# A change to a kernel

A Trainium2 kernel in Tile for eight cores. Each change is traced through the code before it is run; then its result is given, and at the end why.

## The inputs

From the reference program:

~~~python
D_MODEL = 1024
BATCH = 1
SEQ = 1024
DEPTH = 2
CTX_LEN = 256
GRID_W = 64
NA_HEADS = 4
NA_HEAD_DIM = 64
NA_WIN_ROWS = 8
NA_WIN_COLS = 16
NA_QBLOCK_COLS = 16
NA_KBLOCK_COLS = 32
MLA_HEADS = 4
MLA_NOPE_DIM = 64
MLA_ROPE_DIM = 32
MLA_V_DIM = 64
MLA_Q_RANK = 256
MLA_KV_RANK = 128
MLA_QBLOCK = 128
CM_GROUPS = 4
CM_GROUP_DIM = 64
CM_CHUNK = 128
SC_WIDTH = 256
SC_TAPS = 3
NA_WIDTH = NA_HEADS * NA_HEAD_DIM
MLA_WIDTH = MLA_HEADS * MLA_V_DIM
CM_WIDTH = CM_GROUPS * CM_GROUP_DIM
D_MIX = NA_WIDTH + MLA_WIDTH + CM_WIDTH + SC_WIDTH
IN_SIZES = (NA_WIDTH, NA_WIDTH, NA_WIDTH, NA_WIDTH,
            MLA_Q_RANK, MLA_KV_RANK, MLA_ROPE_DIM, MLA_WIDTH,
            CM_WIDTH, CM_WIDTH, CM_WIDTH,
            SC_WIDTH, SC_WIDTH, SC_WIDTH, SC_WIDTH)
D_IN = sum(IN_SIZES)
IN_SPLIT_POINTS = tuple(int(s) for s in np.cumsum(IN_SIZES)[:-1])
ROPE_BASE = 10000.0
NORM_EPS = 1e-6
NEG_INF = -1e9
kernel_name = "hybrid_headgroup_diffusion_block"
def setup_float32(seed: int = 0) -> dict:
    key = jax.random.key(0)
    ks = jax.random.split(key, 24)
    f32 = jnp.float32
    def nrm(k, shape, scale):
        return jax.random.normal(k, shape, f32) * scale
    return {
        "x": nrm(ks[0], (BATCH, SEQ, D_MODEL), 1.0),
        "c": nrm(ks[1], (BATCH, D_MODEL), 1.0),
        "ctx": nrm(ks[2], (BATCH, CTX_LEN, D_MODEL), 1.0),
        "c_ctx": nrm(ks[3], (D_MODEL,), 1.0),
        "norm_g": 1.0 + nrm(ks[4], (DEPTH, D_MODEL), 0.02),
        "w_mod": nrm(ks[5], (DEPTH, D_MODEL, 3 * D_MODEL), 0.5 * D_MODEL ** -0.5),
        "b_mod": nrm(ks[6], (DEPTH, 3 * D_MODEL), 0.01),
        "w_in": nrm(ks[7], (DEPTH, D_MODEL, D_IN), D_MODEL ** -0.5),
        "na_rpb": nrm(ks[8], (DEPTH, NA_HEADS, 2 * NA_WIN_ROWS - 1, 2 * NA_WIN_COLS - 1), 0.1),
        "mla_qn_g": 1.0 + nrm(ks[9], (DEPTH, MLA_Q_RANK), 0.02),
        "mla_w_uq": nrm(ks[10], (DEPTH, MLA_Q_RANK, MLA_HEADS * (MLA_NOPE_DIM + MLA_ROPE_DIM)), MLA_Q_RANK ** -0.5),
        "mla_kvn_g": 1.0 + nrm(ks[11], (DEPTH, MLA_KV_RANK), 0.02),
        "mla_w_ukv": nrm(ks[12], (DEPTH, MLA_KV_RANK, MLA_HEADS * (MLA_NOPE_DIM + MLA_V_DIM)), MLA_KV_RANK ** -0.5),
        "cm_ln_g": 1.0 + nrm(ks[13], (DEPTH, CM_WIDTH), 0.02),
        "cm_w_s": nrm(ks[14], (DEPTH, CM_GROUPS, CM_CHUNK, CM_CHUNK), CM_CHUNK ** -0.5),
        "cm_b_s": 1.0 + nrm(ks[15], (DEPTH, CM_GROUPS, CM_CHUNK), 0.02),
        "sc_w": nrm(ks[16], (DEPTH, SC_TAPS, SC_WIDTH), SC_TAPS ** -0.5),
        "w_out": nrm(ks[17], (DEPTH, D_MIX, D_MODEL), D_MIX ** -0.5),
        "final_g": 1.0 + nrm(ks[18], (D_MODEL,), 0.02),
    }
def setup_float32(seed=0):
    import zlib
    import numpy as np
    out = dict(_drawn_inputs(seed))
    spreads = {}
    factors = {'ctx': 4.721,
     'norm_g': 6.786,
     'b_mod': 5.656,
     'na_rpb': 64.0,
     'mla_qn_g': 45.49,
     'mla_w_uq': 4.696,
     'mla_kvn_g': 49.529,
     'cm_ln_g': 64.0,
     'cm_b_s': 64.0,
     'final_g': 8.28}
    for name, (base, spread) in spreads.items():
        noise = np.random.default_rng([zlib.crc32(name.encode()), seed]).standard_normal(out[name].shape)
        drawn = base * np.exp(spread * noise) if base else spread * noise
        out[name] = jnp.asarray(drawn.astype(out[name].dtype))
    for name, factor in factors.items():
        out[name] = (out[name] * factor).astype(out[name].dtype)
    return out
def setup_inputs():
    return {k: jnp.asarray(v).astype(jnp.bfloat16) for k, v in setup_float32(0).items()}
~~~

## The kernel

This version passes the check below. Parts that the changes do not touch are left out, as marked.

~~~python
import numpy as np
import ml_dtypes
import concourse.bass as bass
from concourse import mybir
from concourse.expressions import smin, smax
from concourse.kernels.custom_comms.mesh import tile_mesh_allgather_device
BF = mybir.dt.bfloat16
F16 = mybir.dt.float16
F32 = mybir.dt.float32
AF = mybir.ActivationFunctionType
ALU = mybir.AluOpType
AX = mybir.AxisListType
ALL = ("core_a", "core_b", "hbm")
GROUPS = [list(range(8))]
EPS = 1e-6
MLA_SCALE = 96 ** -0.5
C_AQ, C_AK, C_AV, C_AG, C_CQ, C_KV, C_BG, C_CU, C_CV, C_CG, C_DB, C_DC, C_DH, C_DG = (
    0, 256, 512, 768, 1024, 1280, 1440, 1696, 1952, 2208, 2464, 2720, 2976, 3232)
W_GROUPS = [("kv", 256, 768), ("lat", 1024, 1440), ("cv", 1952, 2208), ("dch", 2720, 3232),
            ("aq", 0, 256), ("ag", 768, 1024), ("bgcu", 1440, 1952), ("cgdb", 2208, 2720), ("dg", 3232, 3488)]
GK_F = 640
O_MV, O_MC, GV_F = 0, 260, 324
O_V, O_VC, O_HZ, O_GV, GB_F = 0, 260, 324, 340, 404
def input_shard_spec():
    return {
        "x": (None, ALL, None),
        "ctx": (None, ALL, None),
        "w_mod": (None, None, ALL),
    }
def _tables():
# ... lines 31 to 38 left out
    for i in range(8):
        a = np.tile(ang[128 * i:128 * i + 128].T, (4, 1))
# ... lines 41 to 56 left out
def kernel(tc, ins, outs):
    import contextlib
    ET = mybir.EngineType
    with contextlib.ExitStack() as es:
        es.enter_context(tc.manual_schedule(engines={ET.PE, ET.Activation, ET.DVE, ET.SP}))
        _kernel(tc, ins, outs, es)
def _kernel(tc, ins, outs, es):
    nc = tc.nc
    V, S, P, T, D = nc.vector, nc.scalar, nc.gpsimd, nc.tensor, nc.sync
# ... lines 66 to 78 left out
    dp = es.enter_context(tc.tile_pool(name="dram", bufs=1, space=bass.MemoryType.DRAM))
# ... lines 80 to 82 left out
    def bank(name=None, dt=F32, shape=(128, 512)):
        if name is None:
            rot[0] += 1
            name = ("pj", "T", "X", "T")[rot[0] % 4]
        return pp.tile(list(shape), dt, name=name, bufs=nbuf[name])
    def after(a, b, sync=True):
        cl = mybir.DependencyClass.Sync if sync else mybir.DependencyClass.NoSync
        tc.add_manual_dep(a.ins, b.ins.name, mybir.DependencyInfo(cl, mybir.DependencyReason.DATA), reason="order")
        return a
    def gather(dst, src_, name):
        tile_mesh_allgather_device(tc, dst, src_, "R p f -> S p R f", replica_groups=GROUPS, stream=name)
    vc = cp.tile([16, 128], BF, name="vc")
    vs = cp.tile([64, 128], BF, name="vs")
    vs2 = cp.tile([30, 128], BF, name="vs2")
    xcin = cp.tile([128, 2, 1024], BF, name="xcin")
    x_t = xcin[:, 0, :]
    c_t = xcin[0:32, 1, :]
    idj = cp.tile([128, 256], BF, name="idj_t")
    idh = cp.tile([128, 128], F16, name="idh_t")
    S.dma_start(out=x_t, in_=ins["x"][0, :, :])
    S.dma_start(out=idj[:], in_=idj_d[:, :])
    S.dma_start(out=c_t, in_=ins["ctx"][0, :, :])
# ... lines 105 to 108 left out
    wm = [cp.tile([128, 8, 384], BF, name="wm")]
    wm_load = D.dma_start(out=wm[0][:], in_=ins["w_mod"][0, :, :].rearrange("(k p) c -> p k c", p=128))
    uq, ukv, ws, bsb, bias = [], [], [], [], []
    def load_mla(l, dep=None):
        a = cp.tile([128, 2, 384], BF, name=f"uq{l}")
        d = D.dma_start(out=a[:], in_=ins["mla_w_uq"][l, :, :].rearrange("(k p) c -> p k c", p=128))
        uq.append(a)
        if dep is not None:
            after(d, dep)
        a = cp.tile([128, 512], BF, name=f"ukv{l}")
        D.dma_start(out=a[:], in_=ins["mla_w_ukv"][l, :, :])
        ukv.append(a)
    def load_ws(l):
        a = cp.tile([128, 4, 128], BF, name=f"ws{l}")
        D.dma_start(out=a[:], in_=ins["cm_w_s"][l, :, :, :].rearrange("g i j -> i g j"))
        ws.append(a)
    S.dma_start(out=vs[0:16, :], in_=ins["norm_g"][:, :].rearrange("l (k p) -> (l k) p", p=128))
    S.dma_start(out=vs[16:64, :], in_=ins["b_mod"][:, :].rearrange("l (k p) -> (l k) p", p=128))
# ... lines 127 to 131 left out
    zrow = cp.tile([88, 64], BF, name="zrow")
    V.memset(zrow[:], 0.0)
    t2s = []
    for l in range(2):
        t2 = dp.tile([4, 22, 64], BF, name=f"t2_{l}")
        t2s.append(t2)
    cs = cp.tile([128, 2, 160], F32, name="cs")
    W = [{}, {}]
    WO = [None, None]
    recent = [wm_load]
    def chain(d):
        if len(recent) >= 2:
            after(d, recent[-2])
        recent.append(d)
    def load_w(l, names, dep=None):
        for nm in names:
            for nm_, a, b in W_GROUPS:
                if nm == nm_:
                    t = cp.tile([128, 8, b - a], BF, name=f"w_{nm}")
                    W[l][nm] = (t, a)
                    d = D.dma_start(out=t[:], in_=ins["w_in"][l, :, a:b].rearrange("(k p) c -> p k c", p=128))
                    chain(d)
                    if dep is not None:
                        after(d, dep)
    def wcol(l, nm, col, n):
        t, a = W[l][nm]
        return lambda k: t[:, k, col - a: col - a + n]
    def load_wo(l):
        WO[l] = []
        for hf in range(2):
            t = cp.tile([128, 4, 1024], BF, name=f"wo{hf}")
            chain(D.dma_start(out=t[:], in_=ins["w_out"][l, 512 * hf:512 * hf + 512, :].rearrange("(k p) c -> p k c", p=128)))
            WO[l].append(t)
    def load_bsb(l):
        a = cp.tile([128, 2, 128], BF, name=f"bsb{l}")
        for g in range(4):
            D.dma_start(out=a[64 * (g % 2):64 * (g % 2) + 64, g // 2, :],
                        in_=ins["cm_b_s"][l, g:g + 1, :].to_broadcast([64, 128]))
        bsb.append(a)
    def load_bias(l):
        flat = t2s[l][:, :, :].rearrange("h r c -> h (r c)")
        base = rel * 128 + (10 * 64 + 15 - 127)
        win = flat[:, bass.ds(base, 640)]
        s_ = bass.AP(win.tensor, win.offset, [[1, 128], [1408, 4], [1, 640]], None, win.runtime_checks, win.dep_tracking_offset)
        b_ = cp.tile([128, 4, 640], BF, name="bias")
        chain(D.dma_start(out=b_[:], in_=s_))
        bias.append(b_)
    mask = cp.tile([128, 640], BF, name="mask")
    def mask_bias(l, E):
        for h in range(4):
            E.tensor_tensor(bias[l][:, h, :], bias[l][:, h, :], mask[:], ALU.add)
    ones = cp.tile([128, 128], BF, name="ones")
    V.memset(ones[:], 1.0)
    onesf = cp.tile([128, 128], F32, name="onesf")
    V.memset(onesf[:], 1.0)
    epst = cp.tile([128, 1], F32, name="epst")
    V.memset(epst[:], EPS)
    mhalf = cp.tile([128, 4], F32, name="mhalf")
    V.memset(mhalf[:], -0.5)
    xT = cp.tile([128, 8, 160], F32, name="xT")
    vT = cp.tile([128, 110], F32, name="vT")
    modm = [cp.tile([128, 3, 2], F32, name=f"modm{l}") for l in range(2)]
    modg = [cp.tile([128, 8, 6], F32, name=f"modg{l}") for l in range(2)]
    modv = [cp.tile([128, 24, 2], F32, name=f"modv{l}") for l in range(2)]
    Am = [cp.tile([128, 8, 2], F32, name=f"Am{l}") for l in range(2)]
    uqn = [cp.tile([128, 2, 4, 64], F16, name=f"uqn{l}") for l in range(2)]
    uqp = [cp.tile([128, 2, 4, 32], F16, name=f"uqp{l}") for l in range(2)]
    uqr = [cp.tile([128, 2, 4, 32], F16, name=f"uqr{l}") for l in range(2)]
    ukn = [cp.tile([128, 4, 64], F16, name=f"ukn{l}") for l in range(2)]
    uvs = [cp.tile([128, 4, 64], F16, name=f"uvs{l}") for l in range(2)]
    wsT = [cp.tile([128, 4, 128], BF, name=f"wsT{l}") for l in range(2)]
    wkr = cp.tile([128, 8, 64], BF, name="wkr")
    qT = cp.tile([98, 4, 160], F16, name="qT")
    qn = cp.tile([66, 4, 160], F16, name="qn")
    mh = cp.tile([128, 8, 98], F16, name="mh")
    P.memset(mh[:], 0.0)
    zpad = cp.tile([128, 2, 164], F32, name="zpad")
    hzp = cp.tile([128, 10, 8], F32, name="hzp")
    P.memset(hzp[:], 0.0)
    EK = cp.tile([98, 8, GK_F], F16, name="EK")
    EN = cp.tile([66, 8, GK_F], F16, name="EN")
    KC = cp.tile([98, 4, 8, 32], F16, name="KC")
    NC = cp.tile([66, 4, 8, 32], F16, name="NC")
    EV = cp.tile([128, 8, GV_F], F16, name="EV")
    EB = cp.tile([128, 8, GB_F], F16, name="EB")
    GV = cp.tile([128, GV_F], F16, name="GV")
    GB = cp.tile([128, GB_F], F16, name="GB")
    vcm = cp.tile([128, 2, 4, 65], F16, name="vcm")
    vcx = cp.tile([128, 2, 4, 65], F16, name="vcx")
# ... lines 221 to 223 left out
    def mod_mm(l, tag):
        pm = bank(tag, F32, (128, 3, 4))
        for j in range(3):
            for k in range(8):
                T.matmul(pm[:, j, :], lhsT=wm[l][:, k, j * 128:(j + 1) * 128],
                         rhs=cm[:, k, :, :].rearrange("p v h -> p (v h)"), start=(k == 0), stop=(k == 7))
        return pm
    def mod_out(l, pm):
        r = V.tensor_reduce(modm[l][:], pm[:].rearrange("p j (v h) -> p j v h", h=2), AX.X, ALU.add)
        gather(modg[l][:], modm[l][:].rearrange("p j v -> p (j v)"), f"m{l}")
        return r
    def mod_matvec(l):
        return mod_out(l, mod_mm(l, "pj"))
    def mod_vectors(l):
        bm = vT[:, 16 + 24 * l:40 + 24 * l]
        r = V.tensor_tensor(modv[l][:], modg[l][:].rearrange("p r (j v) -> p (r j) v", v=2),
                            bm.unsqueeze(2).to_broadcast([128, 24, 2]), ALU.add)
        V.scalar_tensor_tensor(Am[l][:], modv[l][:, 8:16, :], 1.0,
                               vT[:, 8 * l:8 * l + 8].unsqueeze(2).to_broadcast([128, 8, 2]), ALU.add, ALU.mult)
        return r
# ... lines 244 to 248 left out
    for t_, r0, n in ((EK, 96, 5120), (EN, 64, 5120), (KC, 96, 1024), (NC, 64, 1024)):
        ap = t_[r0:r0 + 2]
        D.dma_start(out=ap.rearrange("p a b -> p (a b)" if n == 5120 else "p a b c -> p (a b c)"), in_=row_d[:, 0:n])
    for hf in range(2):
        tx = bank("S", BF, (128, 1024))
        for k in range(4):
            T.transpose(tx[:, k * 128:(k + 1) * 128], x_t[:, (4 * hf + k) * 128:(4 * hf + k + 1) * 128], idb)
        (S.copy if hf else V.tensor_copy)(xT[:, 4 * hf:4 * hf + 4, 0:128], tx[:, 0:512].rearrange("p (k n) -> p k n", k=4))
    txc = bank("pj", BF, (128, 8, 32))
    for k in range(8):
# ... lines 259 to 264 left out
    th = wp.tile([128, 16], F32, name="cth")
# ... lines 266 to 268 left out
    sil = wp.tile([128, 16], F32, name="csil")
    V.reciprocal(sil[:], th[:])
    V.tensor_tensor(sil[:], sil[:], cvv, ALU.mult)
    cm = cp.tile([128, 8, 2, 2], BF, name="cmov")
# ... lines 273 to 278 left out
    def square(sq, pss, k, n, eng):
        if eng == 0:
            S.activation(sq[:, k, 0:n], xT[:, k, 0:n], AF.Square)
        else:
            V.tensor_tensor(sq[:, k, 0:n], xT[:, k, 0:n], xT[:, k, 0:n], ALU.mult)
    def square_sum(sq, pss, k, n):
        T.matmul(pss[:, 0:n], lhsT=ones[:], rhs=sq[:, k, 0:n], start=(k == 0), stop=(k == 7))
    def rms_end(pss, n):
        rb = wp.tile([128, 160], F32, name="rb")
        S.activation(rb[:, 0:n], pss[:, 0:n], AF.Ln, bias=epst[:], scale=1.0 / 1024)
        S.activation(rb[:, 0:n], rb[:, 0:n], AF.Exp, scale=-0.5)
        return rb
    sq = wp.tile([128, 8, 160], BF, name="sq")
    for k in (0, 4, 1, 5, 2, 6, 3, 7):
        square(sq, None, k, 160, 1 if k < 4 else 0)
    mmi = mod_matvec(0)
    pss = bank("X")
# ... lines 296 to 315 left out
    def mid_loads(dep):
        load_w(0, ["bgcu"], dep)
    def warm(n, tag="X"):
        t_ = bank(tag)
        for _ in range(n):
            T.matmul(t_[:], lhsT=ones[:], rhs=xcin[:, 0, 0:512], start=True, stop=True)
# ... lines 322 to 340 left out
    for l in range(2):
        first = l == 0
        N = 160 if first else 128
        hT = wp.tile([128, 8, 160], F16, name="hT")
        GK = wp.tile([96, GK_F], F16, name="GK")
        GN = wp.tile([64, GK_F], F16, name="GN")
        oT = wp.tile([128, 8, 160], BF, name="oT")
        ga, gb, gc, gd = [wp.tile([128, 2, 160], F32, name=nm) for nm in ("ga", "gb", "gc", "gd")]
# ... lines 349 to 352 left out
        for a_ in range(2):
            V.tensor_scalar(wkv_[:, :, 0, a_, 0, :], wsrc[:, :, a_, 1, :], -1.0, None, ALU.mult)
            V.tensor_copy(wkv_[:, :, 0, a_, 1, :], wsrc[:, :, a_, 0, :])
        if first:
            prep(0, V)
        mod_vectors(l)
        xc = wp.tile([128, 8, 32], F32, name="xc")
        P.tensor_tensor(xc[:], xT[:, :, 128:160], rb[:, 128:160].unsqueeze(1).to_broadcast([128, 8, 32]), ALU.mult)
        P.tensor_tensor(xc[:], xc[:], Am[l][:, :, 1:2].to_broadcast([128, 8, 32]), ALU.mult)
        P.tensor_tensor(hT[:, :, 128:160], xc[:], modv[l][:, 0:8, 1:2].to_broadcast([128, 8, 32]), ALU.add)
        if first:
            for k in (0, 4, 1, 5, 2, 6, 3, 7):
                if k >= 4:
                    S.activation(hT[:, k, 0:128], xn[1][:, k - 4, :], AF.Identity, scale=Am[l][:, k, 0:1], bias=modv[l][:, k, 0:1])
                else:
                    V.tensor_scalar(hT[:, k, 0:128], xn[0][:, k, :], Am[l][:, k, 0:1], modv[l][:, k, 0:1], ALU.mult, ALU.add)
        else:
            xr = wp.tile([128, 4, 128], F32, name="xr")
            for k in range(8):
                V.scalar_tensor_tensor(xr[:, k % 4, :], xT[:, k, 0:128], Am[l][:, k, 0:1], rb[:, 0:128], ALU.mult, ALU.mult)
                S.activation(hT[:, k, 0:128], xr[:, k % 4, :], AF.Identity, bias=modv[l][:, k, 0:1])
        if not first:
            mask_bias(1, V)
        def mm(o, w, n0, n1):
            for k in range(8):
                T.matmul(o, lhsT=w(k), rhs=hT[:, k, n0:n1], start=(k == 0), stop=(k == 7))
        def feat(nm, col, n0, n1, tiles=2, where=None):
            ps = bank(where)
            n = n1 - n0
            for t in range(tiles):
                mm(ps[:, t * n:(t + 1) * n], wcol(l, nm, col + 128 * t, 128), n0, n1)
            return ps[:, 0:tiles * n].rearrange("p (t n) -> p t n", t=tiles)
        def tok(nm, col, n, c0, c1, where=None):
            ps = bank(where)
            w = wcol(l, nm, col, n)
            for k in range(8):
                T.matmul(ps[0:c1 - c0, 0:n], lhsT=hT[:, k, c0:c1], rhs=w(k), start=(k == 0), stop=(k == 7))
            return ps[0:c1 - c0, 0:n]
        pkv = bank("T")
        mm(pkv[:, 0:160], wcol(l, "lat", C_KV, 128), 0, 160)
        sqk = wp.tile([128, 160], F32, name="sqk")
        S.activation(sqk[:], pkv[:, 0:160], AF.Square, scale=128 ** -0.5)
        pcq = feat("lat", C_CQ, 0, N, where="T")
        sqc = wp.tile([128, 2, 160], BF, name="sqc")
# ... lines 397 to 402 left out
        rl = wp.tile([128, 320], F32, name="rl")
# ... lines 404 to 406 left out
        ckvT = wp.tile([128, 160], F16, name="ckvT")
        V.tensor_tensor(ckvT[:], pkv[:, 0:160], rl[:, 0:160], ALU.mult)
        r1 = wp.tile([32, 160], F32, name="r1")
        r2 = wp.tile([32, 160], F32, name="r2")
        kr = wp.tile([32, 160], F16, name="kr")
        V.tensor_tensor(r1[:], pkv[0:32, 160:320], cs[0:32, 1, :], ALU.mult)
        V.tensor_tensor(r2[:], pkv[32:64, 160:320], cs[32:64, 0, :], ALU.mult)
        GAK = GK[:].rearrange("p (h n) -> p h n", h=4)
# ... lines 415 to 427 left out
        GAN = GN[:].rearrange("p (t u n) -> p t u n", t=2, u=2)
# ... lines 429 to 433 left out
        gather(EV[:], GV[:], f"v{l}")
        if first:
            mid_loads(gni)
        cqT = wp.tile([128, 2, 160], F16, name="cqT")
# ... lines 438 to 452 left out
        q1 = wp.tile([128, 160], F32, name="q1")
        q2 = wp.tile([128, 160], F32, name="q2")
        V.tensor_tensor(q1[:, 0:N], pr_[:, 0:N], cs[:, 1, 0:N], ALU.mult)
        V.tensor_tensor(q2[:, 0:N], pr_[:, N:2 * N], cs[:, 0, 0:N], ALU.mult)
        for j in range(2):
            (S.copy if j else V.tensor_copy)(qT[0:64, 2 * j:2 * j + 2, 0:N],
                                            pq[j][0:64, 0:2 * N].rearrange("p (h n) -> p h n", h=2))
        for h in range(4):
            V.tensor_tensor(qT[64:96, h, 0:N], q1[32 * h:32 * h + 32, 0:N], q2[32 * h:32 * h + 32, 0:N], ALU.add)
        QN = qn[0:64, :, :].rearrange("p (t u) n -> p t u n", u=2)
        if first:
            mask_bias(0, P)
        else:
            qps = feat("aq", C_AQ, 0, N, where="X")
            S.mul(QN[:, :, 0, 0:N], qps[0:64, :, :], 0.125)
            S.mul(QN[:, :, 1, 0:N], qps[64:128, :, :], 0.125)
        dcp = feat("dch", C_DC, 0, N)
        dc = w2.tile([128, 2, 160], F32, name="th")
# ... lines 471 to 473 left out
        hz = GB[:, O_HZ:O_HZ + 16].bitcast(BF).rearrange("p (q t e) -> p q t e", q=2, t=2)
        if first:
            V.tensor_tensor(zpad[:, :, 131:163], dc[:, :, 128:160], dhp[:, :, 128:160], ALU.mult)
        edges = ((1, 128), (131, 162)) if first else ((1, 128),)
        for i, (e0, e1) in enumerate(edges):
            ze = zpad[:, :, e0:e1 + 1:e1 - e0]
            V.tensor_copy(hz[:, 0, :, 2 * i:2 * i + 2], ze)
            V.tensor_tensor(hz[:, 1, :, 2 * i:2 * i + 2], ze, hz[:, 0, :, 2 * i:2 * i + 2], ALU.subtract)
        S.preload_act_table_set("gelu_and_others")
        if first:
            cvc = feat("cv", C_CV, 128, 160)
            gbi = S.activation(GB[:, O_GV:O_GV + 64], cvc.rearrange("p t n -> p (t n)"), AF.Gelu)
        gather(EB[:], GB[:], f"b{l}")
        def layer_norm(gv, vn, m):
            st = w2.tile([128, 4, 6], F32, name="lnst")
            mv = w2.tile([128, 4, 2], F32, name="lnmv")
# ... lines 490 to 493 left out
            rs = w2.tile([128, 4], F32, name="lnrs")
            P.tensor_scalar(rs[0:m, :], mv[0:m, :, 1], EPS, None, ALU.add)
            P.tensor_tensor(rs[0:m, :], rs[0:m, :], mhalf[0:m, :], ALU.pow)
            def finish():
                for g in range(4):
                    V.tensor_scalar(vn[:, g * 64:(g + 1) * 64], gv[:, g * 64:(g + 1) * 64], mv[0:m, g, 0:1], rs[0:m, g:g + 1],
                                    ALU.subtract, ALU.mult)
            return finish
        def gate_mm(nm, col, where):
            ps = feat(nm, col, 0, N, where=where)
            th = w2.tile([128, 2, 160], F32, name="th")
            S.activation(th[:, :, 0:N], ps, AF.Tanh, scale=0.5)
            return ps, th
        def gate_out(dst, ps, th):
            V.scalar_tensor_tensor(dst[:, :, 0:N], th[:, :, 0:N], 1.0, ps, ALU.add, ALU.mult)
        def gate(nm, col, dst, where="X"):
            r = gate_mm(nm, col, where)
            late.append(lambda: gate_out(dst, *r))
        late = []
        def flush():
            while late:
                late.pop(0)()
        nmx = wp.tile([128, 8], F32, name="nmx")
        vn = wp.tile([128, 256], F16, name="vn")
        nmc = wp.tile([128, 4], F32, name="nmc")
        rden = wp.tile([128, 8], F32, name="rden")
        ob = wp.tile([128, 256], F16, name="ob")
        oa = wp.tile([128, 256], F16, name="oa")
        st_ = {}
        def ctx_keys(dst, Eg, n):
            for r in range(0, 8, 4):
                V.tensor_copy(dst[0:n, :, r:r + 4, :].rearrange("p h r n -> p r h n"),
                              Eg[0:n, r:r + 4, :].rearrange("p r (h c) -> p r h c", h=4)[:, :, :, 128:160])
        nmh = wp.tile([128, 8, 2], F32, name="nmh")
        def spin(o, n):
            for _ in range(n):
                T.matmul(o, lhsT=ones[:], rhs=xcin[:, 0, 0:o.shape[1]], start=True, stop=True)
        def s1(k):
            u, j = H[k]
            sp = bank("S")
            spin(sp[:], {0: 4, 3: 1}.get(k, 0))
            if u is None:
                for e in range(2):
                    h = 2 * j + e
                    T.matmul(sp[:, 256 * e:256 * e + 256].rearrange("p (r n) -> p r n", r=8), lhsT=qT[0:96, h, 0:128],
                             rhs=EK[0:96, :, h * 160 + 128:h * 160 + 160], start=True, stop=True)
            elif u[0] == 0:
                h = u[1]
                T.matmul(sp[:].rearrange("p (r n) -> p r n", r=4), lhsT=qT[0:96, h, 0:128],
                         rhs=EK[0:96, 4 * j:4 * j + 4, h * 160:h * 160 + 128], start=True, stop=True)
            else:
                h = u[1]
                q = qn[0:64, h, 0:128]
                if j == 0:
                    T.matmul(sp[:, 0:512], lhsT=jrev, rhs=bias[l][:, h, 0:512], start=True, stop=False)
                    T.matmul(sp[:, 0:512].rearrange("p (r n) -> p r n", r=4), lhsT=q,
                             rhs=EN[0:64, bass.ds(sbt, 4), h * 160:h * 160 + 128], start=False, stop=True)
                else:
                    T.matmul(sp[:, 0:128], lhsT=jrev, rhs=bias[l][:, h, 512:640], start=True, stop=False)
                    T.matmul(sp[:, 0:128], lhsT=q, rhs=EN[0:64, bass.ds(sbt + 4, 1), h * 160:h * 160 + 128].rearrange("p r n -> p (r n)"),
                             start=False, stop=True)
                    T.matmul(sp[:, 128:384].rearrange("p (r n) -> p r n", r=8), lhsT=q,
                             rhs=EN[0:64, :, h * 160 + 128:h * 160 + 160], start=True, stop=True)
            st_["s", k] = sp
        def mx(k):
            u, j = H[k]
            sp = st_["s", k]
            if u is None:
                V.tensor_reduce(nmc[:, 2 * j:2 * j + 2], sp[:].rearrange("p (h n) -> p h n", h=2), AX.X, ALU.max, negate=True)
            else:
                n = 384 if u[0] == 1 and j == 1 else 512
                V.tensor_reduce(nmh[:, 4 * u[0] + u[1], j:j + 1], sp[:, 0:n], AX.X, ALU.max, negate=True)
        def hl(b):
            x, h = b
            c0, r0 = 4 * x + h, (96, 64)[x]
            nm = nmx[:, c0:c0 + 2]
            V.tensor_tensor(nm, nmh[:, c0:c0 + 2, 0], nmh[:, c0:c0 + 2, 1], ALU.min)
            if x == 0:
                V.tensor_tensor(nm, nm, nmc[:, h:h + 2], ALU.min)
            V.tensor_scalar(mh[:, c0:c0 + 2, r0], nm, 0.0625, None, ALU.mult)
            V.scalar_tensor_tensor(mh[:, c0:c0 + 2, r0 + 1], nm, 0.0625, mh[:, c0:c0 + 2, r0], ALU.mult, ALU.subtract)
        def rt(b):
            x, h = b
            r0 = (96, 64)[x]
            pm = bank("X", F32, (128, 2, 128))
            for j in range(2):
                T.matmul(pm[0:r0 + 2, j, :], lhsT=mh[:, 4 * x + h + j, 0:r0 + 2], rhs=idh[:], start=True, stop=True)
            st_["r", b] = pm
        def rc(b):
            x, h = b
            r0 = (96, 64)[x]
            S.copy((qT, qn)[x][r0:r0 + 2, h:h + 2, 0:128], st_["r", b][r0:r0 + 2, :, :])
        CH = (((0, 4), (4, 8), (8, 10)), ((0, 4), (4, 7)))
        def s2(u, c):
            x, h = u
            b0, b1 = CH[x][c]
            sp = bank("T", F32, (128, 4, 128))
            for b in range(b0, b1):
                o = sp[:, b - b0, :]
                if x == 0:
                    k = EK[:, b, h * 160:h * 160 + 128] if b < 8 else KC[:, h, 4 * (b - 8):4 * (b - 8) + 4, :].rearrange("p r n -> p (r n)")
                    T.matmul(o, lhsT=k, rhs=qT[:, h, 0:128], start=True, stop=True)
                elif b < 5:
                    T.matmul(o, lhsT=bias[l][:, h, b * 128:(b + 1) * 128], rhs=jrev, start=True, stop=False)
                    T.matmul(o, lhsT=EN[:, bass.ds(sbt + b, 1), h * 160:h * 160 + 128].rearrange("p r n -> p (r n)"),
                             rhs=qn[:, h, 0:128], start=False, stop=True)
                else:
                    T.matmul(o, lhsT=NC[:, h, 4 * (b - 5):4 * (b - 5) + 4, :].rearrange("p r n -> p (r n)"), rhs=qn[:, h, 0:128],
                             start=True, stop=True)
            if c == 0:
                st_["p", u] = w2.tile([128, (10, 7)[x], 128], F16, name=("ptm", "ptn")[x])
            S.activation(st_["p", u][:, b0:b1, :], sp[:, 0:b1 - b0, :], AF.Exp)
        def pv_(u):
            x, h = u
            pt = st_["p", u]
            po = bank("pj")
            spin(po[:, 128:512], (1, 1, 1, 2, 2, 2, 2, 2)[U.index(u)] if first else (1, 1, 1, 2, 2, 0, 0, 0)[U.index(u)])
            n = (10, 7)[x]
            for b in range(n):
                if x == 0:
                    vv = EV[:, b, h * 65:(h + 1) * 65] if b < 8 else vcm[:, b - 8, h, :]
                else:
                    vv = (EB[:, bass.ds(sbt + b, 1), h * 65:(h + 1) * 65].rearrange("p r n -> p (r n)") if b < 5
                          else vcx[:, b - 5, h, :])
                T.matmul(po[:, 0:65], lhsT=pt[:, b, :], rhs=vv, start=(b == 0), stop=(b == n - 1))
            st_["o", u] = po
        def ev_(u):
            x, h = u
            col = 4 * x + h
            po = st_["o", u]
            V.reciprocal(rden[:, col:col + 1], po[:, 64:65])
            S.activation((ob, oa)[x][:, h * 64:(h + 1) * 64], po[:, 0:64], AF.Copy, scale=rden[:, col:col + 1])
        def fold_t(x, t):
            tt = bank("X", F16, (128, 128))
            T.transpose(tt[:], (ob, oa)[x][:, t * 128:(t + 1) * 128], idh[:])
            st_["f", x, t] = tt
        def fold_o(x, t):
            gt, kt = ((gb, 2), (ga, 0))[x]
            V.scalar_tensor_tensor(oT[:, kt + t, 0:128], st_["f", x, t][:], 0.5, gt[:, t, 0:128], ALU.mult, ALU.mult)
        def ctx_pre(Eg, off, nm):
            vcf = wp.tile([128, 2, 8, 32], F16, name="vcf")
            V.tensor_copy(vcf[:].rearrange("p t r n -> p r t n"), Eg[:, :, off:off + 64].rearrange("p r (t n) -> p r t n", t=2))
            st_["vcf", nm] = vcf
        def ctx_t(nm):
            t_ = bank("X", F16, (128, 4, 128))
            for kb in range(2):
                for t in range(2):
                    T.transpose(t_[:, 2 * kb + t, :], st_["vcf", nm][:, t, 4 * kb:4 * kb + 4, :].rearrange("p r n -> p (r n)"), idh[:])
            st_["vct", nm] = t_
        def ctx_out(dst, nm):
            S.copy(dst[:, :, :, 0:64], st_["vct", nm][:].rearrange("p (k t) (u c) -> p k (t u) c", k=2, u=2))
        def sgu_mm(vn_, rhs, n):
            ps = bank("X")
            psv = ps[:, 0:2 * n].rearrange("p (t n) -> p t n", t=2)
            for g in range(4):
                T.matmul(psv[64 * (g % 2):64 * (g % 2) + 64, g // 2, :], lhsT=vn_[:, g * 64:(g + 1) * 64], rhs=rhs[:, g, :],
                         start=True, stop=True)
            st_["sgu"] = psv
        def sgu_out(bsrc, n, n0):
            so = [w2.tile([128, 128], F32, name="so") for _ in range(2)]
            for t in range(2):
                V.scalar_tensor_tensor(so[t][:, 0:n], st_["sgu"][:, t, :], vT[:, 90 + 2 * l + t:91 + 2 * l + t], bsrc[:, t, :],
                                       ALU.mult, ALU.add)
            for t in range(2):
                V.scalar_tensor_tensor(oT[:, 4 + t, n0:n0 + n], so[t][:, 0:n], 0.5, gc[:, t, n0:n0 + n], ALU.mult, ALU.mult)
        def chunk_pre():
            st_["wsTc"] = cp.tile([128, 4, 32], BF, name="wsTc")
            V.tensor_copy(st_["wsTc"][:], wsT[0][:, :, bass.ds(dof, 32)])
            st_["bsc"] = cp.tile([128, 2, 32], BF, name="bsc")
            V.tensor_copy(st_["bsc"][:], bsb[0][:, :, bass.ds(dof, 32)])
        def chunk_gvf():
            st_["gvf"] = wp.tile([128, 2, 4, 32], F16, name="gvf")
            V.tensor_copy(st_["gvf"][:].rearrange("p t r n -> p r t n"),
                          EB[:, bass.ds(chv, 4), O_GV:O_GV + 64].rearrange("p r (t n) -> p r t n", t=2))
        def chunk_t():
            t_ = bank("X", F16, (128, 2, 128))
            for t in range(2):
                T.transpose(t_[:, t, :], st_["gvf"][:, t, :, :].rearrange("p r n -> p (r n)"), idh[:])
            st_["gvt"] = t_
        def chunk_copy():
            st_["gvc"] = wp.tile([128, 256], F32, name="gv")
            S.copy(st_["gvc"][:], st_["gvt"][:].rearrange("p t n -> p (t n)"))
        def chunk_norm():
            st_["vnc"] = wp.tile([128, 256], F16, name="vnc")
            st_["vncf"] = layer_norm(st_["gvc"][:], st_["vnc"][:], 128)
        def conv_in():
            hv = EB[:, :, O_HZ:O_HZ + 16].bitcast(BF)
            V.tensor_tensor(hzp[:, 1:9, :], hv[:, :, 0:8], hv[:, :, 8:16], ALU.add)
            hl_ = hzp[:].rearrange("p s (t e) -> p s t e", t=2)
            V.tensor_copy(zpad[:, :, 0:1], hl_[:, bass.ds(pidv, 1), :, 1:2].rearrange("p s t e -> p (s t) e"))
            V.tensor_copy(zpad[:, :, 129:130], hl_[:, bass.ds(pidv + 2, 1), :, 0:1].rearrange("p s t e -> p (s t) e"))
            if first:
                V.tensor_copy(zpad[:, :, 130:131], hl_[:, bass.ds(pidv, 1), :, 3:4].rearrange("p s t e -> p (s t) e"))
                V.tensor_copy(zpad[:, :, 163:164], hl_[:, bass.ds(pidv + 2, 1), :, 2:3].rearrange("p s t e -> p (s t) e"))
        nz = 162 if first else 128
        def cw(i):
            return vT[:, 78 + 6 * l + 2 * i:80 + 6 * l + 2 * i].unsqueeze(2).to_broadcast([128, 2, nz])
        def conv_first():
            y = wp.tile([128, 2, 162], F32, name="cy")
            z = wp.tile([128, 2, 162], F32, name="cz")
            P.tensor_tensor(y[:, :, 0:nz], zpad[:, :, 0:nz], cw(0), ALU.mult)
            for i in (1, 2):
                P.tensor_tensor(z[:, :, 0:nz], zpad[:, :, i:nz + i], cw(i), ALU.mult)
                P.tensor_tensor(y[:, :, 0:nz], y[:, :, 0:nz], z[:, :, 0:nz], ALU.add)
            st_["cy"] = y
        def conv_rest():
            y = st_["cy"]
            V.scalar_tensor_tensor(oT[:, 6:8, 0:128], y[:, :, 0:128], 0.5, gd[:, :, 0:128], ALU.mult, ALU.mult)
            if first:
                V.scalar_tensor_tensor(oT[:, 6:8, 128:160], y[:, :, 130:162], 0.5, gd[:, :, 128:160], ALU.mult, ALU.mult)
        def c_mm(br):
            sp = bank("X")
            for h in range(4):
                o = sp[32 * h:32 * h + 32, 0:256].rearrange("p (r n) -> p r n", r=8)
                if br == 0:
                    T.matmul(o, lhsT=qn[0:64, h, 128:160], rhs=EN[0:64, :, h * 160 + 128:h * 160 + 160],
                             start=True, stop=True, tile_position=(0, 32 * h))
                else:
                    T.matmul(o, lhsT=qT[0:96, h, 128:160], rhs=EK[0:96, :, h * 160 + 128:h * 160 + 160],
                             start=True, stop=True, tile_position=(0, 32 * h))
            st_["cs", br] = sp
        def c_soft(br):
            sp = st_["cs", br]
            nm = wp.tile([128, 3], F32, name=f"cnm{br}")
            V.tensor_reduce(nm[:, 0:1], sp[:, 0:256], AX.X, ALU.max, negate=True)
            pr = wp.tile([128, 256], F16, name=f"prc{br}")
            S.activation(pr[:], sp[:, 0:256], AF.Exp, bias=nm[:, 0:1], accum_out=nm[:, 1:2])
            st_["c", br] = pr, nm
        def c_norm(br):
            pr, nm = st_["c", br]
            V.reciprocal(nm[:, 2:3], nm[:, 1:2])
            V.tensor_scalar(pr[:], pr[:], nm[:, 2:3], None, ALU.mult)
        def c_t(br):
            tt = bank("X", F16, (128, 2, 128))
            for b in range(2):
                T.transpose(tt[:, b, :], st_["c", br][0][:, b * 128:(b + 1) * 128], idh[:])
            st_["ct", br] = tt
        def c_tc(br):
            pt = wp.tile([128, 2, 128], F16, name=f"ptc{br}")
            V.tensor_copy(pt[:], st_["ct", br][:])
            st_["cp", br] = pt
        def c_pv(br):
            vx = (vcx, vcm)[br]
            po = bank("X")
            for h in range(4):
                for kb in range(2):
                    T.matmul(po[0:32, h * 64:(h + 1) * 64], lhsT=st_["cp", br][:, kb, 32 * h:32 * h + 32],
                             rhs=vx[:, kb, h, 0:64], start=(kb == 0), stop=(kb == 1))
            st_["co", br] = po
        def c_ev(br):
            oc = wp.tile([32, 256], F16, name=f"oc{br}")
            S.copy(oc[:], st_["co", br][0:32, 0:256])
            st_["oc", br] = oc
        def c_ft(br):
            tt = bank("X", F16, (128, 2, 128))
            for t in range(2):
                T.transpose(tt[:, t, 0:32], st_["oc", br][:, t * 128:(t + 1) * 128], idh[0:32, 0:32])
            st_["cf", br] = tt
        def c_fold(br):
            gt, kt = (ga, 0) if br == 0 else (gb, 2)
            V.scalar_tensor_tensor(oT[:, kt:kt + 2, 128:160], st_["cf", br][:, :, 0:32], 0.5, gt[:, :, 128:160], ALU.mult, ALU.mult)
        def ws_t(l_):
            t = bank("X", BF, (128, 4, 128))
            for g in range(4):
                T.transpose(t[:, g, :], ws[l_][:, g, :], idb)
            st_["ws"] = t
        def ws_out(l_):
            S.copy(wsT[l_][:], st_["ws"][:])
        def db_mm():
            ps = bank("X")
            for t in range(2):
                mm(ps[:, t * N:(t + 1) * N], wcol(l, "cgdb", C_DB + 128 * t, 128), 0, N)
            st_["db"] = ps
        def db_out():
            V.tensor_tensor(gd[:, :, 0:N], gd[:, :, 0:N], st_["db"][:, 0:2 * N].rearrange("p (t n) -> p t n", t=2), ALU.mult)
        def late_loads():
            load_w(0, ["cgdb"], gbi)
            load_w(0, ["dg", "ag"])
            load_ws(0)
            load_mla(1)
            load_ws(1)
            t = cp.tile([128, 8, 384], BF, name="wm")
            wm.append(t)
            chain(D.dma_start(out=t[:], in_=ins["w_mod"][1, :, :].rearrange("(k p) c -> p k c", p=128)))
            load_bsb(0)
            load_bsb(1)
            load_wo(0)
            load_w(1, ["lat", "kv", "dch", "cv", "aq", "bgcu", "cgdb", "dg", "ag"])
        if first:
            late_loads()
        M = [(0, h) for h in range(4)]
        Nn = [(1, h) for h in range(4)]
        U = [M[0], M[1], Nn[0], Nn[1], M[2], M[3], Nn[2], Nn[3]]
        def F(f, *a):
            return lambda: f(*a)
        def nop():
            pass
        def ag_mm():
            st_["ag"] = gate_mm("ag", C_AG, "X")
        def ag_out():
            gate_out(ga, *st_["ag"])
        def mod1_mm():
            st_["mod1"] = mod_mm(1, "X")
        def mod1_out():
            mod_out(1, st_["mod1"])
        ctxv = [(False, [F(ctx_pre, EB, O_VC, "n")]), (True, [F(ctx_t, "n"), F(ctx_out, vcx, "n")])]
        conv = (False, [conv_in, conv_first, nop, nop, nop, nop, conv_rest])
        sgux = (True, [F(sgu_mm, vn, wsT[l], 128), F(sgu_out, bsb[l], 128, 0)])
        def cg_mm():
            st_["cg"] = gate_mm("cgdb", C_CG, "X")
        def cg_out():
            gate_out(gc, *st_["cg"])
            gx()
        def dg_mm():
            st_["dg"] = gate_mm("dg", C_DG, "X")
        def dg_out():
            gate_out(gd, *st_["dg"])
        def bg_mm():
            st_["bg"] = gate_mm("bgcu", C_BG, "X")
        def bg_out():
            gate_out(gb, *st_["bg"])
        bgj = (True, [bg_mm, bg_out])
        cgj = (True, [cg_mm, cg_out])
        dgj = (True, [dg_mm, dg_out])
        agj = (True, [ag_mm, ag_out])
        dbj = (True, [db_mm, db_out])
        if first:
            def cj(br, n):
                return ((True, [F(c_mm, br), F(c_soft, br), F(c_norm, br)]), (True, [F(c_t, br), F(c_tc, br)]),
                        (True, [F(c_pv, br), F(c_ev, br)]), (True, [F(c_ft, br), F(c_fold, br)]))[n]
            jobs = [bgj, cj(1, 0), ctxv[0], cgj, ctxv[1], (False, [chunk_gvf]), (True, [chunk_t, chunk_copy, chunk_norm, nop, nop, lambda: st_["vncf"]()]),
                    cj(0, 0), dgj, cj(1, 1), agj, (True, [F(ws_t, 0), F(ws_out, 0)]), dbj, cj(0, 1), conv, cj(1, 2),
                    (False, [chunk_pre]), sgux, cj(0, 2),
                    (True, [lambda: sgu_mm(st_["vnc"], st_["wsTc"], 32), lambda: sgu_out(st_["bsc"], 32, 128)]),
                    cj(1, 3), cj(0, 3), (False, [F(prep, 1, P)]), (True, [mod1_mm, mod1_out]), (True, [F(ws_t, 1), F(ws_out, 1)])]
        else:
            def vn_stats():
                st_["vnf"] = layer_norm(gv[:], vn[:], 128)
            jobs = [bgj, ctxv[0], (False, [vn_stats, nop, lambda: st_["vnf"]()]), cgj, ctxv[1], dgj, (False, [conv_in, conv_first]), agj, sgux, dbj,
                    (False, [conv_rest])]
        active = []
        def point():
            for a in list(active):
                a.pop(0)()
                if not a:
                    active.remove(a)
            while jobs:
                x_, stages = jobs.pop(0)
                stages = list(stages)
                stages.pop(0)()
                if stages:
                    active.append(stages)
                if x_:
                    break
        def gx():
            V.tensor_tensor(gc[:, :, 0:N], gc[:, :, 0:N], gu[:, :, 0:N], ALU.mult)
        pw = {}
        def w_out(cts, ks):
            for k in ks:
                for j, ct in enumerate(cts):
                    T.matmul(pw[cts][:, N * j:N * j + N], lhsT=WO[l][k // 4][:, k % 4, ct * 128:(ct + 1) * 128], rhs=oT[:, k, 0:N],
                             start=(k == ORD[0] and j == 0), stop=(k == ORD[-1] and j == len(cts) - 1))
        ORD = (6, 7, 2, 3, 0, 4, 5, 1) if first else (4, 5, 6, 7, 2, 0, 3, 1)
        B0, B1, B2 = (0, 1, 2), (3, 4, 5), (6, 7)
        H = [(None, 0), (None, 1)] + [(u, j) for u in U for j in range(2)]
        if first:
            for k in range(3):
                s1(k)
            mx(0)
            s1(3)
            cvp = tok("cv", C_CV, 256, 0, 128, "pj")
            gv = wp.tile([128, 256], F32, name="gv")
            S.activation(gv[:], cvp, AF.Gelu)
            mx(1)
            s1(4)
            mx(2)
            s1(5)
            vn_finish = layer_norm(gv[:], vn[:], 128)
            qps = feat("aq", C_AQ, 0, N, where="X")
            for k in (3, 4, 5):
                mx(k)
            hl(U[0])
            V.tensor_scalar(QN[:, :, 0, 0:N], qps[0:64, :, :], 0.125, None, ALU.mult)
            S.mul(QN[:, :, 1, 0:N], qps[64:128, :, :], 0.125)
            ups = feat("bgcu", C_CU, 0, N, where="pj")
            gu = wp.tile([128, 2, 160], F32, name="gu")
            S.activation(gu[:, :, 0:N], ups, AF.Gelu)
            S.preload_act_table_set("exp_and_others")
            rt(U[0])
            rc(U[0])
            for k in (6, 7, 8):
                s1(k)
            ctx_keys(KC, EK, 96)
            ctx_keys(NC, EN, 64)
            for k in range(6, 8):
                mx(k)
                s1(k + 3)
            ctx_pre(EV, O_MC, "m")
            ctx_t("m")
            ctx_out(vcm, "m")
            vn_finish()
        else:
            for k in range(3):
                s1(k)
            cvp = tok("cv", C_CV, 256, 0, 128, "pj")
            gv = wp.tile([128, 256], F32, name="gv")
            S.activation(gv[:], cvp, AF.Gelu)
            mx(0)
            s1(3)
            mx(1)
            s1(4)
            ups = feat("bgcu", C_CU, 0, N, where="X")
            gu = wp.tile([128, 2, 160], F32, name="gu")
            S.activation(gu[:, :, 0:N], ups, AF.Gelu)
            S.preload_act_table_set("exp_and_others")
            for k in range(2, 6):
                mx(k)
                s1(k + 3)
            hl(U[0])
            rt(U[0])
            rc(U[0])
            mx(6)
            s1(9)
            mx(7)
            s1(10)
            ctx_keys(KC, EK, 96)
            ctx_pre(EV, O_MC, "m")
            jobs.insert(0, (False, [F(ctx_keys, NC, EN, 64)]))
            jobs.insert(0, (False, [F(ctx_t, "m"), F(ctx_out, vcm, "m")]))
        for i in range(8):
            s2(U[i], 0)
            s2(U[i], 1)
            for k in (2 * i + 8, 2 * i + 9):
                if k < 18:
                    mx(k)
            if not first and i >= 6:
                B = (B0, B1)[i - 6]
                pw[B] = bank("S")
                w_out(B, ORD[0:6])
            point()
            pad = [] if first else [nop]
            if first and i % 2 == 0 and i < 6:
                hl(U[i + 2])
                jobs.insert(0, (True, [F(rt, U[i + 2]), F(rc, U[i + 2])]))
            if i > 0:
                pv_(U[i - 1])
                ev_(U[i - 1])
                if i % 2 == 0:
                    x_, h_ = U[i - 1]
                    jobs.insert(0, (first, pad + [F(fold_t, x_, h_ // 2), F(fold_o, x_, h_ // 2)]))
            if not first and i % 2 == 0 and i < 6:
                hl(U[i + 2])
                jobs.insert(0, (False, [nop, F(rt, U[i + 2]), F(rc, U[i + 2])]))
            point()
            for k in (2 * i + 11, 2 * i + 12):
                if k < 18:
                    s1(k)
            if U[i][0] == 0:
                s2(U[i], 2)
            point()
        if first:
            for B in (B0, B1, B2):
                pw[B] = bank("S")
            w_out(B0, ORD[0:4])
            point()
            while jobs or active:
                point()
            pv_(U[7])
            ev_(U[7])
            w_out(B1, ORD[0:4])
            w_out(B2, ORD[0:4])
            for B in (B0, B1, B2):
                w_out(B, ORD[4:7])
        else:
            pw[B2] = bank("S")
            w_out(B2, ORD[0:6])
            while jobs or active:
                point()
            pv_(U[7])
            ev_(U[7])
            for B in (B0, B1, B2):
                w_out(B, ORD[6:7])
        fold_t(U[7][0], U[7][1] // 2)
        fold_o(U[7][0], U[7][1] // 2)
        sq = wp.tile([128, 8, 160], BF, name="sq")
        pss = bank("X")
        def residual(cts):
            for j, ct in enumerate(cts):
                o_ = N * j
                V.scalar_tensor_tensor(xT[:, ct, 0:128], pw[cts][:, o_:o_ + 128], modv[l][:, 16 + ct, 0:1], xT[:, ct, 0:128],
                                       ALU.mult, ALU.add)
                if first:
                    V.scalar_tensor_tensor(xT[:, ct, 128:160], pw[cts][:, o_ + 128:o_ + 160], modv[l][:, 16 + ct, 1:2],
                                           xT[:, ct, 128:160], ALU.mult, ALU.add)
                square(sq, pss, ct, N, 0)
        S.preload_act_table_set("natural_log_exp_and_others")
        for B in (B0, B1, B2):
            w_out(B, ORD[7:])
        residual(B0)
        residual(B1)
        residual(B2)
        wt = bank("T")
        for ct in B0 + B1 + B2:
            if first:
                T.matmul(wt[:, 0:256], lhsT=ones[:], rhs=xcin[:, 0, 0:256], start=True, stop=True)
            square_sum(sq, pss, ct, N)
        if first:
            warm(9)
        rb = rms_end(pss, N)
        if first:
            load_bias(1)
            load_wo(1)
    yT = wp.tile([128, 8, 160], F16, name="hT")[:, :, 0:128].bitcast(BF)
    ytb = wp.tile([128, 8, 160], BF, name="oT")[:].rearrange("p a b -> p (a b)")
    for half in range(2):
        for k in range(4 * half, 4 * half + 4):
            V.scalar_tensor_tensor(yT[:, k, :], xT[:, k, 0:128], vT[:, 64 + k:65 + k], rb[:, 0:128], ALU.mult, ALU.mult)
        yt = ytb[:, half * 512:(half + 1) * 512]
        tp = bank("pj", BF, (128, 512))
        for k in range(4):
            T.transpose(tp[:, k * 128:(k + 1) * 128], yT[:, half * 4 + k, :], idb)
        S.copy(yt, tp[:])
        Y = cp.tile([128, 8, 512], BF, name=("w_kv", "w_dch")[half])
        gather(Y[:], yt, f"f{half}")
        D.dma_start(out=out[0, :, half * 512:(half + 1) * 512].rearrange("(r p) d -> p r d", p=128), in_=Y[:])
~~~

## The check

Each version is built for the chip and then run in the instruction-level simulator with its race detector on. The run must end, and the outputs must be finite and agree with the reference within bounds. A version can fail by a data race, a semaphore race, a deadlock, NaN or inf, wrong values, a read of memory that it has not written, or a refusal by the build. The simulator fills memory that was never written with NaN and refuses most reads of bytes that still belong to an earlier tile. Tile gives a tile its slot at its first write; tiles of one tag take their slots in the order in which the code first writes them, while other ready work may be reordered; a deadlock over slots is found when the kernel is built.

## Change 1, to the kernel above

~~~diff
--- before.py
+++ after.py
@@ -607,7 +607,7 @@
             x, h = u
             pt = st_["p", u]
             po = bank("pj")
-            spin(po[:, 128:512], (1, 1, 1, 2, 2, 2, 2, 2)[U.index(u)] if first else (1, 1, 1, 2, 2, 0, 0, 0)[U.index(u)])
+            spin(po[:, 128:512], (1, 1, 1, 2, 2, 2, 0, 0)[U.index(u)] if first else (1, 1, 1, 2, 2, 0, 0, 0)[U.index(u)])
             n = (10, 7)[x]
             for b in range(n):
                 if x == 0:
@@ -853,7 +853,7 @@
                 for j, ct in enumerate(cts):
                     T.matmul(pw[cts][:, N * j:N * j + N], lhsT=WO[l][k // 4][:, k % 4, ct * 128:(ct + 1) * 128], rhs=oT[:, k, 0:N],
                              start=(k == ORD[0] and j == 0), stop=(k == ORD[-1] and j == len(cts) - 1))
-        ORD = (6, 7, 2, 3, 0, 4, 5, 1) if first else (4, 5, 6, 7, 2, 0, 3, 1)
+        ORD = (2, 0, 3, 6, 7, 4, 5, 1) if first else (4, 5, 6, 7, 2, 0, 3, 1)
         B0, B1, B2 = (0, 1, 2), (3, 4, 5), (6, 7)
         H = [(None, 0), (None, 1)] + [(u, j) for u in U for j in range(2)]
         if first:
@@ -926,6 +926,10 @@
             for k in (2 * i + 8, 2 * i + 9):
                 if k < 18:
                     mx(k)
+            if first and i == 6:
+                for B in (B0, B1, B2):
+                    pw[B] = bank("S")
+                    w_out(B, ORD[0:2])
             if not first and i >= 6:
                 B = (B0, B1)[i - 6]
                 pw[B] = bank("S")
@@ -953,17 +957,17 @@
             point()
         if first:
             for B in (B0, B1, B2):
-                pw[B] = bank("S")
-            w_out(B0, ORD[0:4])
+                w_out(B, ORD[2:3])
             point()
             while jobs or active:
                 point()
+            for B in (B0, B1):
+                w_out(B, ORD[3:5])
             pv_(U[7])
             ev_(U[7])
-            w_out(B1, ORD[0:4])
-            w_out(B2, ORD[0:4])
+            w_out(B2, ORD[3:5])
             for B in (B0, B1, B2):
-                w_out(B, ORD[4:7])
+                w_out(B, ORD[5:7])
         else:
             pw[B2] = bank("S")
             w_out(B2, ORD[0:6])
~~~

### Trace

1. The diff, hunk by hunk.
   - `pv_`: the `spin` counts of layer 0 for `U[6]` and `U[7]` go from 2 to 0. This touches the "pj" bank, columns 128:512.
   - `ORD` of layer 0 goes from `(6, 7, 2, 3, 0, 4, 5, 1)` to `(2, 0, 3, 6, 7, 4, 5, 1)`. This touches the `oT` and `WO` index and the `start` and `stop` flags on the `pw` banks.
   - In the loop at `first and i == 6`, three "S" banks are taken and `w_out(B, ORD[0:2])` runs for all three column groups, reading `oT[:, 2, 0:160]` and `oT[:, 0, 0:160]`.
   - After the loop, the `bank("S")` calls are removed, `ORD[2:3]` runs before the drain of the jobs, `ORD[3:5]` runs around `pv_(U[7])`, and `ORD[5:7]` follows. `ORD[7:]` is unchanged.

2. The spins. `spin(o, n)` with n = 0 issues no matmul. Who reads `po[:, 128:512]`? `ev_` reads `po[:, 64:65]` and `po[:, 0:64]`, and the P·V matmuls write `po[:, 0:65]` with `start=(b == 0)`. Layer 1 already passes 0 here. The spin results have no reader, so losing them changes no value.

3. Coverage of k. The slices are 0:2, 2:3, 3:5, 5:7 and 7:. B0 and B1 get `ORD[3:5]` before `pv_(U[7])` and B2 gets it after. Each of B0, B1 and B2 therefore receives all eight k once: 2, 0, 3, 6, 7, 4, 5, 1. Each index of `WO[0][k // 4][:, k % 4, ...]` stays within 0..1 and 0..3.

4. PSUM flags. Are the accumulation groups still sound? `start` is true at k = 2, j = 0 only, and `stop` at k = 1 on the last j. A bank holds at most 3 × 160 = 480 fp32 columns, under 512. The Trainium skill's PSUM page says that `first_mm` clears the bits of the whole 2 KiB bank and that later matmuls overwrite where the bit is clear. So j = 1 and j = 2 at k = 2 overwrite, and later k accumulate. No other group opens in those banks before `residual`.

5. The "S" tag taken earlier. Does a score tile still need one? `s1` runs for k = 2i+11 and 2i+12 below 18, so the last is k = 17 at i = 3. `mx(16)` and `mx(17)` run at i = 4. At i = 6 every score bank has had its last reader, and no "S" tile follows in layer 0. Layer 0 held three "S" banks together before the change as well, so the number fits. The slots do not block.

6. Now the data. `w_out` uses `rhs=oT[:, k, 0:N]` with N = 160 in layer 0, so it reads the 128 latent columns and the 32 context columns. Who writes k = 2 and k = 0? Latent columns: `fold_o(0, 0)` writes `oT[:, 2, 0:128]` and `fold_o(1, 0)` writes `oT[:, 0, 0:128]`. Context columns: `c_fold(1)` writes `oT[:, 2:4, 128:160]` and `c_fold(0)` writes `oT[:, 0:2, 128:160]`. These last two are the second stages of `cj(1, 3)` and `cj(0, 3)`. Have all four run when i = 6 is reached?

7. Run `point()` by hand. Each call advances the active stages and starts jobs up to and including the first one flagged True; there are three calls per trip.
   - i = 0: bgj; the inserted rt/rc of `U[2]`; cj(1,0).
   - i = 1: ctxv[0] with cgj; ctxv[1]; chunk_gvf with the chunk_t job.
   - i = 2: cj(0,0); then `U[1]` = (0, 1) inserts a fold in front of the rt of `U[4]`, so the second point runs `fold_t(0, 0)` and the third runs `fold_o(0, 0)` and starts rt. `oT[:, 2, 0:128]` is written.
   - i = 3: dgj; cj(1,1); agj.
   - i = 4: the ws_t job for layer 0; fold for `U[3]` = (1, 1), so `fold_t(1, 0)`; then `fold_o(1, 0)` with rt of `U[6]`. `oT[:, 0, 0:128]` is written.
   - i = 5: dbj; cj(0,1); conv with cj(1,2).

   At the start of i = 6 eighteen points have run. Still queued are chunk_pre, sgux, cj(0,2), the chunk sgu job, cj(1,3), cj(0,3), prep, mod1 and ws_t for layer 1.

8. Follow the new block. It stands before the first `point()` of i = 6, so `w_out(B, ORD[0:2])` is traced here. cj(1,2), whose `c_pv(1)` feeds `c_ev`, was only just started, with `c_ev(1)` still active; cj(0,2) has not started at all. Continuing: i = 6 gives chunk_pre with sgux, the fold for `U[5]` = (0, 3), then cj(0,2). i = 7 gives the chunk sgu job, cj(1,3) and cj(0,3). Thus `c_fold(1)` is issued at the third point of i = 7, and `c_fold(0)` at the point after the loop. Both come after the matmuls that read those columns.

9. Could dependency tracking put the write first? It orders accesses by the order in which the code makes them: a read issued before the write becomes a write-after-read, so `c_fold` waits for the matmul. PE and DVE are also under `manual_schedule`, so the sequence stands. Does some other line fill `oT[:, 0:4, 128:160]` earlier? The printed writers of `oT` are `fold_o` (columns 0:128), `sgu_out` (k = 4, 5), `conv_rest` (k = 6, 7) and `c_fold`. No printed memset covers the tile, and the left-out spans inside the layer body stand before the job code. Layer 0 is the first use of tag "oT", so no earlier layer wrote the slot either. The 32 context columns at k = 2 and k = 0 have no writer before this read.

10. The remaining reads. `ORD[2:3]`, k = 3, runs right after the loop and before its point. `fold_o(0, 1)` ran at the third point of i = 6, and `c_fold(1)` at the third point of i = 7, so k = 3 is complete. k = 6 and 7 come after the drain, and `conv_rest` has run by then, including columns 128:160. k = 4 and 5 are written by `sgu_out` in both column ranges before the drain ends. k = 1 needs `fold_o(1, 1)`, which precedes `ORD[7:]`. Only k = 2 and k = 0 at i = 6 come too early.

11. Consequence. Each `pw` bank takes unwritten bytes into its context columns, `o_ + 128:o_ + 160`. Filled with NaN, they would spread through `residual` into `xT[:, ct, 128:160]`, then `rb`, and through layer 1's context keys and values into the output. The latent columns at that point are sound.

12. Weighing. Spins, flags, banks and coverage hold. The hoisted `w_out(B, ORD[0:2])` reads `oT[:, 2, 128:160]` and `oT[:, 0, 128:160]` before `c_fold` has written them, and this is certain on every schedule. The forecast is a failure on a read of never-written memory; NaN is the symptom of the same fault and ranks second.

Verdict before the run: it reads memory that it has not written, or goes out of bounds (chance of passing: 3 in 100).

### Result

The version read memory that it had not written, or went out of bounds.

~~~text
concourse.bass_interp.WorkerFailure: Worker process crashed during simulation: 1 (exit code 1), 2 (exit code 1), 3 (exit code 1), 4 (exit code 1), 5 (exit code 1), 6 (exit code 1), 7 (exit code 1), 8 (exit code 1)
Worker 1 raised RuntimeError: Attempt to read data for sbuf tensor oT_367 (id: 74) accessed memory that's partially uninitialized
(The other workers' errors are in this exception's `raised`, and on stderr.)
~~~

## Trying a fix

Steps 8 and 9 found this fault. The message's partially uninitialized `oT_367` is layer 0's `oT`, read by the hoisted `w_out(B, ORD[0:2])`: latent columns 0:128 of k = 2 and 0 are written, context columns 128:160 are not. Worker 1's message names no columns.

~~~diff
--- before.py
+++ after.py
@@ -849,9 +849,9 @@
             V.tensor_tensor(gc[:, :, 0:N], gc[:, :, 0:N], gu[:, :, 0:N], ALU.mult)
         pw = {}
-        def w_out(cts, ks):
+        def w_out(cts, ks, n0=0, n1=N):
             for k in ks:
                 for j, ct in enumerate(cts):
-                    T.matmul(pw[cts][:, N * j:N * j + N], lhsT=WO[l][k // 4][:, k % 4, ct * 128:(ct + 1) * 128], rhs=oT[:, k, 0:N],
-                             start=(k == ORD[0] and j == 0), stop=(k == ORD[-1] and j == len(cts) - 1))
+                    T.matmul(pw[cts][:, N * j + n0:N * j + n1], lhsT=WO[l][k // 4][:, k % 4, ct * 128:(ct + 1) * 128], rhs=oT[:, k, n0:n1],
+                             start=(k == ORD[0] and j == 0 and n0 == 0), stop=(k == ORD[-1] and j == len(cts) - 1))
         ORD = (2, 0, 3, 6, 7, 4, 5, 1) if first else (4, 5, 6, 7, 2, 0, 3, 1)
         B0, B1, B2 = (0, 1, 2), (3, 4, 5), (6, 7)
@@ -930,5 +930,5 @@
                 for B in (B0, B1, B2):
                     pw[B] = bank("S")
-                    w_out(B, ORD[0:2])
+                    w_out(B, ORD[0:2], 0, 128)
             if not first and i >= 6:
                 B = (B0, B1)[i - 6]
@@ -958,8 +958,11 @@
         if first:
             for B in (B0, B1, B2):
+                w_out(B, ORD[0:1], 128, N)
                 w_out(B, ORD[2:3])
             point()
             while jobs or active:
                 point()
+            for B in (B0, B1, B2):
+                w_out(B, ORD[1:2], 128, N)
             for B in (B0, B1):
                 w_out(B, ORD[3:5])
~~~

At i = 6 only latent columns are read. Context columns of k = 2 follow `c_fold(1)`, after the loop; those of k = 0 follow `c_fold(0)`, after the drain. Every k still reaches every column once. The new risk is the flags: the later context matmuls must not clear the bank, so `start` is kept to `n0 == 0`; k = 2 then overwrites its context columns where the bits are clear. Slots and coverage are otherwise as traced, so a pass is likely. Chance of passing: 91 in 100.

The patched version passed the check.

The run confirms that the split reads and the `n0 == 0` guard pass together; the patched version was not run on a chip, and no hunk was tested alone. The patch cures the fault. It gives up the early start for the context columns of k = 2 and k = 0, which take 16 extra matmuls. Layer 1 needs no mending, since its N is 128.

## Why change 1 failed

The deciding rule is that of the check: memory never written may as a rule not be read by a plain matmul. Tile orders accesses as the code makes them, so a write issued later cannot feed an earlier read. Before the change, k = 2 was first read after the loop, when `c_fold(1)` had been issued, and k = 0 after the drain, when `c_fold(0)` had been too.

A chip would meet the fault too (not run): the matmul would multiply whatever SBUF held into the context residual, which layer 1's context keys and values use.

The trace in hindsight. The forecast was right. Steps 6 to 9 decided it: they found the writers of the context columns, counted the points, and placed `c_fold` after the read. Recounted, the schedule holds: three points a trip, eighteen before i = 6, cj(1,3) and cj(0,3) started at i = 7. Step 10 finds k = 3 complete before `ORD[2:3]`; the patched version still reads it there and passes. The result bears out step 9's argument that no unprinted line had filled all of those columns. Step 11's NaN path was not reached, since the read itself was refused.

To carry over. When a read is moved earlier, here the operand of an accumulating matmul, list the writers of every range that it covers, context columns as well as latent ones, and count the job queue to see whether each has been issued before the new place.
